# A change to a kernel

A Trainium2 kernel in Tile. Each change is traced through the code before it is run; then its result is given, and at the end why.

## The inputs

From the reference program:

~~~python
D_MODEL = 2048
BATCH = 1
SEQ = 512
DEPTH = 1
DEC_BATCH = 8
DEC_SEQ = 4
PAST_LEN = 2048
PAGE_SIZE = 128
A_HEADS = 8
A_KV_HEADS = 4
A_HEAD_DIM = 128
A_WIDTH = A_HEADS * A_HEAD_DIM
A_KV_WIDTH = A_KV_HEADS * A_HEAD_DIM
IDX_HEADS = 16
IDX_DIM = 64
TOPK_MAX = 256
Q_BLOCK = 128
ROPE_THETA = 10000.0
CHUNK = 128
B_GROUPS = 8
B_GROUP_DIM = 128
B_WIDTH = B_GROUPS * B_GROUP_DIM
N_MEM = 256
M_HEADS = 4
M_HEAD_DIM = 256
M_WIDTH = M_HEADS * M_HEAD_DIM
EPS = 1e-6
SPLIT_SIZES = (A_WIDTH, A_KV_WIDTH, A_KV_WIDTH, IDX_HEADS * IDX_DIM, IDX_DIM, IDX_HEADS, A_WIDTH,
               B_WIDTH, B_WIDTH, B_WIDTH,
               M_WIDTH, M_WIDTH,
               D_MODEL, D_MODEL, D_MODEL)
D_IN = sum(SPLIT_SIZES)
kernel_name = "hybrid_dsa_chunkmlp_memxattn_step"
_gather_rows = jax.vmap(lambda rows, idx: rows[idx])
_first_inputs = setup_inputs
_narrow_inputs = setup_inputs
~~~

The reference program's inputs, by name, type and shape:

~~~text
x_prompt: float32 [1, 512, 2048]
x_sample: float32 [8, 4, 2048]
cache_k: float32 [160, 128, 4, 128]
cache_v: float32 [160, 128, 4, 128]
cache_kidx: float32 [160, 128, 64]
cache_mem_k: float32 [8, 256, 4, 256]
cache_mem_v: float32 [8, 256, 4, 256]
page_table: int32 [8, 16]
mem_prompt: float32 [1, 256, 2048]
g_pre: float32 [2048]
w_in: float32 [2048, 15440]
g_q: float32 [128]
g_k: float32 [128]
g_mq: float32 [256]
g_mk: float32 [256]
g_mem: float32 [2048]
w_mem_kv: float32 [2048, 2048]
g_sgu: float32 [1024]
w_s: float32 [8, 128, 128]
b_s: float32 [8, 128]
w_pa: float32 [1024, 2048]
w_pb: float32 [1024, 2048]
w_pc: float32 [1024, 2048]
w_out: float32 [2048, 2048]
~~~

## The kernel

This version passes the check below. Parts that the changes do not touch are left out, as marked.

~~~python
from collections import deque
from contextlib import ExitStack
import concourse.bass as bass
import concourse.tile as tile
from concourse import mybir
from concourse._compat import with_exitstack
F32 = mybir.dt.float32
F32R = mybir.dt.float32r
BF16 = mybir.dt.bfloat16
I32 = mybir.dt.int32
U32 = mybir.dt.uint32
AF = mybir.ActivationFunctionType
# ... lines 13 to 41 left out
C_AG, C_BU, C_BV, C_BG, C_CQ, C_CG, C_RA, C_RB, C_RC = (
# ... lines 43 to 56 left out
        self.ready, self.used, self.by, self.tags = {}, {}, {}, {}
# ... lines 58 to 209 left out
):
    nc = tc.nc
    flow = Flow()
    V, S, G, PE, SP = (Engine(flow, e, k) for e, k in (
# ... lines 214 to 254 left out
        return flow.tile(small, shape, dt, name, bufs=bufs)
# ... lines 256 to 265 left out
    G.memset(warm, 0.0)
    S.activation(warm, warm, AF.Identity, scale=1.0)
    G.memset(ident, 0.0)
    G.affine_select(out=ident, in_=ident, pattern=[[-1, 128]], compare_op=OP.not_equal,
# ... lines 270 to 281 left out
        V.tensor_scalar(i, v.bitcast(I32), 1, None, op0=OP.logical_shift_right)
# ... lines 283 to 291 left out
    def either():
        return G if flow.sooner(pm[0]) else V
# ... lines 294 to 327 left out
    class Weights:
# ... lines 329 to 367 left out
        def adds(self):
            for i, (key, add) in enumerate(self.steps):
# ... lines 370 to 373 left out
                (ta, k), (tb, _) = self.tiles[a], self.tiles[b]
                yield due(ta, tb)
                s = self.sums.take(key)
                either().tensor_tensor(s, ta, tb, op=op)
# ... lines 378 to 534 left out
    def have(*names):
        return lambda: all(n in flags for n in names)
# ... lines 537 to 663 left out
    def mem_unit(c):
# ... lines 665 to 667 left out
        def emit(z, h, hl):
            for kk in range(n):
                kt = h * n + kk
                while "mem%d" % (kt // 4) not in flags:
                    yield have("mem%d" % (kt // 4))
                for t in range(2):
                    a = [m[:, kt, t * 128:(t + 1) * 128] for m in memT]
                    mm3(z[:, t, :], a, (hl[0][:, kk, :], hl[1][:, kk, :]), start=kt == 0, stop=kt == KT - 1)
                    yield
        def done(z):
            mos = []
            for t in range(2):
                mo = flow.tile(ep, [128, 512], F32, "mo", bufs=3)
                S.activation(mo, z[:, t, :], AF.Identity, scale=flags["memrs%d" % t])
                mos.append(mo)
            mem_jobs.append((c, mos))
        return Unit(parts, emit, done, after=have("mem"))
    jobs = deque()
    live = [0]
    mpool.update(z=zpool, r=lambda: flow.tile(zpool, [128, T], F32, "rz", bufs=1))
    def zfree():
        return live[0] < NZ
    def keep_z(job, m=128):
        def done(z):
            zc = flow.tile(mpool["z"], [128, T], F32, "zc", bufs=NZ)
            S.copy(halves(zc[:m]), z[:m])
            live[0] += 1
            jobs.append(job(zc))
        return done
    def r_done(n, f):
        def done(z):
            sg = mpool["r"]()
            S.activation(halves(sg), z, AF.Sigmoid)
            SP.dma_start(r_d[n][f * 128:(f + 1) * 128, :], sg)
        return done
    def in_unit(c0, job, m=128):
        return columns(w_in, c0, m, KT, h_rhs, keep_z(job, m), zfree)
    r_list = deque((n, c0, f) for n, c0 in (("b", C_RB), ("c", C_RC), ("a", C_RA)) for f in range(KT))
    def r_unit():
        n, c0, f = r_list.popleft()
        return columns(w_in, c0 + f * 128, 128, KT, h_rhs, r_done(n, f))
    pool2 = {}
    zlive, zmade = deque(), []
    def h_block(name):
        return *blocks[name], have("T3") if name == "T3" else None
    def pair(cols, done, cond=None):
        return Pair(w_in, cols, KT, h_block, lambda: [zring() for _ in range(2)], done, cond)
    def zring():
        t = flow.tile(pool2["ev"], [128, T], F32, "zc", bufs=4)
        zlive.append(t.tensor.name)
        zmade.append(t.tensor.name)
        return t
    def zfree2():
        return not any(n in zlive for n in zmade[-4:-2])
    def r_pair():
        fs = [r_list.popleft() for _ in range(2)]
        def done(i, d):
            n, _, f = fs[i]
            S.activation(d, d, AF.Sigmoid)
            SP.dma_start(r_d[n][f * 128:(f + 1) * 128, :], d)
            zlive.remove(d.tensor.name)
        return pair([c0 + f * 128 for _, c0, f in fs], done)
    def job_pair(c0, g, job):
        def done(i, d):
            live[0] += 1
            jobs.append(job(g + i)(d))
        return pair([c0 + (g + i) * 128 for i in range(2)], done)
    def drop(zc):
        live[0] -= 1
        if zc.tensor.name in zlive:
            zlive.remove(zc.tensor.name)
    mem_units = [mem_unit(c) for c in range(4)]
    in_units = []
    JOB = {}
    def late(name, *a):
        def job(zc):
            yield from JOB[name](zc, *a)
        return job
    for h in range(4):
        for dt in range(2):
            in_units.append(in_unit(C_CQ + (2 * h + dt) * 128, late("cq", h, dt)))
    for m in range(8):
        in_units.append(in_unit(C_AQI + m * 128, late("qi", m)))
    in_units.append(in_unit(C_AKI, late("ki"), 80))
    for g in range(4):
# ... lines 753 to 761 stand in the diff
    turn_units = [r_unit() for _ in range(NT)]
    fast_units = []
    for g in range(0, 8, 2):
        fast_units.append(job_pair(C_BU, g, lambda g: late("bu", g)))
        fast_units.append(job_pair(C_BG, g, lambda g: late("bg", g)))
    for f in range(0, 8, 2):
        fast_units.append(job_pair(C_CG, f, lambda f: late("gate", f, oc_d, gc_d, "oc", "matt3")))
    for f in range(0, 8, 2):
        fast_units.append(job_pair(C_AG, f, lambda f: late("gate", f, oa_d, ga_d, "oa", "att3")))
    while r_list:
        fast_units.append(r_pair())
    FO = {n: range(KT) for n in "bc"}
    FO["a"] = [h * 8 + k for k in range(8) for h in range(2)]
    o_parts = {}
    mT = []
    mstate = {}
    def o_rhs(n):
        return lambda k: o_parts[n, k]
    def o_ready(n):
        return lambda k: lambda: (n, k) in o_parts
    def o_over():
        freed[0] += 1
    freed = [0]
    def merge_done(n, f):
        def done(z):
            mstate["evac"](n, f, z)
        return done
    merge_units = []
    for n, w in (("b", w_pb), ("c", w_pc), ("a", w_pa)):
        for i, f in enumerate(FO[n]):
            merge_units.append(columns(w, f * 128, 128, 8, o_rhs(n), merge_done(n, f),
                                       ready=o_ready(n) if i == 0 else None, over=o_over if i == KT - 1 else None))
    out_units = [columns(w_out, f * 128, 128, KT, lambda k: (mT[0][:, k, :], mT[1][:, k, :]),
                         (lambda f: lambda z: mstate["out"](f, z))(f)) for f in range(2)]
    def out_pair(f):
        return Pair(w_out, [(f + i) * 128 for i in range(2)], KT, h_block, lambda: mstate["dest"](),
                    lambda i, d: outq.append((f + i, d)))
    outq = deque()
    last_units = [out_pair(f) for f in range(2, KT, 2)]
    early_units = mem_units
    for u in early_units + in_units + turn_units + fast_units + merge_units + out_units + last_units:
        u.add()
    weights.raws.add(wp, NRAW)
    weights.his.add(wp, NW)
    weights.los.add(wp, NW)
    weights.his.add(ep, 4, "whi2")
    weights.los.add(ep, 4, "wlo2")
    span2 = fast_units[0].first, merge_units[0].first
    def only(i):
        if i < in_units[0].first:
            return None
        return None if span2[0] <= i < span2[1] or i >= last_units[0].first else (wp,)
    weights.only = only
    class Until:
        def __init__(self, gen):
            self.gen, self.wait, self.over = gen, None, False
        def phase(self, limit):
            while not self.over and not limit():
                w = self.wait
                if w is not None and callable(w):
                    yield lambda: limit() or w()
                    if limit():
                        return
                elif w is not None:
                    yield w
                try:
                    self.wait = next(self.gen)
                except StopIteration:
                    self.over = True
    streams = [Until(g()) for g in (weights.loads, weights.adds, weights.casts, weights.subs)]
    def wphase(name):
        return [s.phase(lambda: name in ended) for s in streams]
    ended = {}
    def phase_main(units, name):
        yield from project(units)
        ended[name] = 1
    flow.run(phase_main(early_units, "mem"), [early_stream(), x_fetch(), mem_stream()] + wphase("mem"))
    for r in (weights.his, weights.los):
        r.drop(ep)
    early.close()
    keep, tpool, rpool, kpool, apool, spool = (pool(n) for n in ("keep", "tpool", "rpool", "kpool", "apool", "spool"))
    def TP_(name="tp", dt=F32):
        return flow.tile(mpool["tp"], [128, T], dt, name, tag="tp", bufs=4)
    mpool["tp"] = tpool
    def KK(name="kk", dt=F32R, n=512):
        return flow.tile(kpool, [128, T], dt, name, tag="kk", bufs=8)[:, :n]
    def PT(name="pt", dt=F32):
        return flow.tile(apool, [128, 512], dt, name, tag="pt", bufs=4)
    def PH(name="ph", dt=F32R):
        return flow.tile(apool, [128, 512], dt, name, tag="ph", bufs=4)
    def OT(name="ot"):
        return flow.tile(apool, [128, 256], F32, name, tag="ot", bufs=2)
    def TS(name="ts", dt=F32):
        return flow.tile(spool, [128, 512], dt, name, tag="ts", bufs=5)
    def RP(name="rp"):
        return flow.tile(rpool, [128, 2 * T], F32, name, tag="rp", bufs=2)
    def K1(shape, name, dt=F32):
        return flow.tile(keep, shape, dt, name)
    def v4(ap, a=4):
        return ap[:, :512].rearrange("p (a b) -> p a b", a=a)
    kih, kil = K1([128, T], "kih", F32R), K1([128, T], "kil", F32R)
    wT = K1([128, 5, 16], "wT")
    ssq = K1([128, 5, 8], "ssq")
    cms = K1([128, 4, 4], "cms")
    selbs = K1([128, 1280], "selb")
    selb = [selbs[:, o:o + n] for o, n in ((1152, 128), (0, 256), (768, 384), (256, 512))]
    wz = K1([128, 4, NS], "wz", F32R)
    sidx = K1([64, 256], "sidx", U32)
    gidx = K1([128, 2, NS], "gidx", U32)
    smask = K1([128, 2, NS], "smask")
    nmask = K1([128, 2, NS], "nmask")
    kTs = K1([128, 4, NS], "kTs")
    hd = K1([128, 2052], "hold")
    sc, best = hd[:64, :1028], hd[:64, 1796:]
    sTv, pnv, oaSv = hd[:, :512], hd[:NS, 512:768], hd[:, 768:1024]
    qsv = qi_d.rearrange("(j d) t -> d j t", d=64)
    kcols = k_prompt.rearrange("b s h d -> (b s) (h d)").rearrange("(t p) c -> p t c", p=128)
    vcols = v_prompt.rearrange("b s h d -> (b s) (h d)").rearrange("(t p) c -> p t c", p=128)
    bvd = bv_d[:TP, :].rearrange("(t p) c -> p t c", p=128)
    tab = {}
    def rope_rows(src, blk, cos, sin, p):
        sw = TP_("sw")
        for b in range(p // blk):
# ... lines 885 to 891 stand in the diff
        tp = yield from psum("pp")
        tr(tp[:NS, :n], src[:n, TP:])
        yield due(tp)
        o = sm([NS, 128], "orow2", bufs=3)
        S.copy(o[:, :n], tp[:NS, :n])
        yield due(o)
        return o[:, :n]
    def prompt_tr(src, n=128):
        tp = yield from psum("pp")
        for t in range(4):
            tr(tp[:, t * n:(t + 1) * n], src[:n, t * 128:(t + 1) * 128])
        yield due(tp)
        return tp[:, :4 * n].rearrange("p (t c) -> p t c", t=4)
    def job_qi(zc, m):
        yield due(zc)
        yield from rope_rows(zc, 32, tab["cosi"], tab["sini"], 128)
        yield due(zc)
        SP.dma_start(qi_d[m * 128:(m + 1) * 128, :], zc)
        live[0] -= 1
        if m == 7:
            flags["qi"] = 1
    def job_ki(zc):
        yield due(zc)
        wi = TP_("wi")
        S.activation(wi[:16], zc[64:80], AF.Identity, scale=0.03125)
        yield from rope_rows(zc, 32, tab["cosi"], tab["sini"], 64)
        V.tensor_copy(zc[64:128], zc[:64])
        split_from(kih, kil, zc)
        tp = yield from psum("pp")
        for t in range(4):
            tr(tp[:, t * 16:(t + 1) * 16], wi[:16, t * 128:(t + 1) * 128])
        tr(tp[:NS, 64:80], wi[:16, TP:])
        yield due(tp)
        V.tensor_copy(wT[:, :4, :], tp[:, :64].rearrange("p (t j) -> p t j", t=4))
        V.tensor_copy(wT[:NS, 4, :], tp[:NS, 64:80])
        yield due(wT)
        SP.dma_start(w_d, wT[:NS, 4, :])
        flags["ki"] = 1
        tp = yield from prompt_tr(zc, 64)
        o = TP_("orow")
        ov = o[:, :256].rearrange("p (t c) -> p t c", t=4)
        S.copy(ov, tp)
        yield due(o)
        SP.dma_start(kidx_prompt.rearrange("b (t p) d -> p (b t) d", p=128), ov)
        o = yield from sample_tr(zc, 64)
        SP.dma_start(kidx_sample.rearrange("b t d -> (b t) d"), o)
        live[0] -= 1
    def rope_table(g):
        t = RP("rtab")[:, :1024].rearrange("p (k t c) -> p k t c", k=4, t=4)
        cs = TP_("cs")[:, :512].rearrange("p (i t c) -> p i t c", i=2, t=4)
        for i in range(2):
            SP.dma_start(cs[:, i], rope_tab[2 + i, :TP, :64].rearrange("(t p) c -> p t c", p=128))
        gb = sm([128, 128], "gb128", bufs=1)
        bcast(gb, g, 128)
        yield due(cs, gb)
        for k, (i, o) in enumerate(((0, 0), (1, 64), (0, 64), (1, 0))):
            V.tensor_mul(t[:, k], cs[:, i], gb[:, None, o:o + 64].to_broadcast([128, 4, 64]))
        return t
    def norm_rope(zc, tb):
        tp = yield from prompt_tr(zc)
        y = v4(TP_("y"))
        S.copy(y, tp)
        ss = sm([128, 4], "ss4", bufs=2)
        for t in range(4):
            S.activation(junk_a, y[:, t, :], AF.Square, accum_out=ss[:, t:t + 1])
        yield due(ss)
        r = rsqrt(ss, 128, 128, 4)
        for t in range(4):
            V.tensor_scalar(y[:, t, :], y[:, t, :], r[:, t:t + 1], None, op0=OP.mult)
# ... lines 961 to 967 stand in the diff
        V.tensor_add(o[:, :, 64:], o[:, :, 64:], u[:, :, 64:])
        yield due(o)
        return o
    def rows4(d):
        return d.rearrange("(t p) c -> p t c", p=128)
    def job_k(zc, g):
        if g == 0:
            tab["q"] = yield from rope_table(g_q)
            tab["k"] = yield from rope_table(g_k)
        yield due(zc)
        o2 = yield from sample_tr(zc)
        SP.dma_start(raw_d[:, 1024 + g * 128:1024 + (g + 1) * 128], o2)
        o = yield from norm_rope(zc, tab["k"])
        live[0] -= 1
        SP.dma_start(kcols[:, :, g * 128:(g + 1) * 128], o)
        SP.dma_start(rows4(k_d)[:, :, g * 128:(g + 1) * 128], o)
    def job_v(zc, g):
        yield due(zc)
        o2 = yield from sample_tr(zc)
        SP.dma_start(v_sample.rearrange("b s h d -> (b s) (h d)")[:, g * 128:(g + 1) * 128], o2)
        SP.dma_start(vs_d[:, g * 128:(g + 1) * 128], o2)
        tp = yield from prompt_tr(zc)
        live[0] -= 1
        o = v4(TP_("vrow"))
        S.copy(o, tp)
        yield due(o)
        SP.dma_start(vcols[:, :, g * 128:(g + 1) * 128], o)
        SP.dma_start(rows4(v_d)[:, :, g * 128:(g + 1) * 128], o)
    def job_q(zc, h):
        yield due(zc)
        o2 = yield from sample_tr(zc)
        SP.dma_start(raw_d[:, h * 128:(h + 1) * 128], o2)
        o = yield from norm_rope(zc, tab["q"])
        live[0] -= 1
        SP.dma_start(rows4(q_d)[:, :, h * 128:(h + 1) * 128], o)
        if h % 2:
            flags["kvq%d" % (h // 2)] = 1
    def job_cq(zc, h, dt):
        yield due(zc)
        o2 = yield from sample_tr(zc)
        SP.dma_start(cqr_d[:, (2 * h + dt) * 128:(2 * h + dt + 1) * 128], o2)
        tp = yield from prompt_tr(zc)
        for t in range(4):
            S.activation(junk_a, tp[:, t, :], AF.Square, accum_out=ssc[dt][:, t:t + 1])
        SP.dma_start(cq_d[(2 * h + dt) * 128:(2 * h + dt + 1) * 128, :], zc[:, :TP])
        live[0] -= 1
        if dt:
            ss = sm([128, 4], "ssc", bufs=1)
            V.tensor_add(ss, ssc[0], ssc[1])
            r = rsqrt(ss, 256, 128, 4)
            V.tensor_scalar(cms[:, h, :], r, SC, None, op0=OP.mult)
            flags["cq%d" % h] = 1
    ssc = [K1([128, 4], "ssc%d" % i) for i in range(2)]
    def job_bv(zc, g):
        yield due(zc)
        gc = slice(g * 128, (g + 1) * 128)
        o2 = yield from sample_tr(zc)
        SP.dma_start(bv_d[TP:, gc], o2)
        S.activation(junk_a[:NS], o2, AF.Square, accum_out=ssq[:NS, 4, g:g + 1])
        tp = yield from prompt_tr(zc)
        live[0] -= 1
        o = v4(TP_("bvrow"))
        S.copy(o, tp)
        for t in range(4):
            S.activation(junk_a, o[:, t, :], AF.Square, accum_out=ssq[:, t, g:g + 1])
        yield due(o)
        SP.dma_start(bvd[:, :, gc], o)
        if g == 7:
            flags["bv"] = 1
    mix = {}
    def job_bu(zc, g):
        yield have("mix%d" % g)
        mix[g] = s = TP_("mix")
        SP.dma_start(s, mix_d[g * 128:(g + 1) * 128, :])
        yield due(zc, s)
        V.tensor_mul(s, zc, s)
        drop(zc)
    def silu_times(zc, o, dst):
        sg = TP_("sg")
        S.activation(sg, zc, AF.Sigmoid)
# ... lines 1048 to 1056 left out
    def job_gate(zc, f, o_d, g_d, *ready):
        yield have(*ready)
# ... lines 1059 to 1063 left out
    JOB.update(qi=job_qi, ki=job_ki, k=job_k, v=job_v, q=job_q, cq=job_cq, bv=job_bv, bu=job_bu, bg=job_bg,
# ... lines 1065 to 1077 left out
    def page_rows():
# ... lines 1079 to 1084 left out
        G.iota(pio, pattern=[[0, 1]], base=0, channel_multiplier=1)
        V.tensor_scalar(pio, pio, 7, None, op0=OP.bitwise_and)
        piof = sm([128, 1], "piof", bufs=1)
        V.tensor_scalar(piof, pio, 4.0, None, op0=OP.mult)
        ptf = sm([128, 8], "ptf", bufs=1)
        V.tensor_scalar(ptf, ptb, 32.0, piof, op0=OP.mult, op1=OP.add)
# ... lines 1091 to 1095 left out
    def sample_index():
# ... lines 1097 to 1100 left out
        def fetch(n):
            if n < len(order):
                c, pr = order[n]
                kg = TS("kg")
                for e in range(2):
                    G.indirect_dma_start(out=kg[:, e * 256:(e + 1) * 256], out_offset=None, in_=kidx_rows,
# ... lines 1107 to 1110 left out
        G.memset(own, 1.0)
        G.affine_select(out=own, in_=own, pattern=[[128, 4], [-16, NS]], compare_op=OP.is_ge, fill=0.0,
                        base=0, channel_multiplier=1)
        G.affine_select(out=own, in_=own, pattern=[[-128, 4], [16, NS]], compare_op=OP.is_ge, fill=0.0,
                        base=15, channel_multiplier=-1)
        nb = sm([NS, NS], "nb", bufs=1)
        G.memset(nb, 0.0)
        G.affine_select(out=nb, in_=nb, pattern=[[-4, 8], [-1, 4]], compare_op=OP.is_ge, fill=MASKED,
                        base=0, channel_multiplier=1)
        G.affine_select(out=nb, in_=nb, pattern=[[4, 8], [0, 4]], compare_op=OP.is_ge, fill=MASKED,
# ... lines 1121 to 1123 left out
        yield have("qi", "ki")
# ... lines 1125 to 1132 left out
        V.tensor_scalar(wcol, wcol, 0.0, 2.0, op0=OP.is_ge, op1=OP.mult)
# ... lines 1134 to 1218 left out
    def prompt_index():
        G.memset(selb[0], 0.0)
        G.affine_select(out=selb[0], in_=selb[0], pattern=[[-1, 128]], compare_op=OP.is_ge, fill=-1e30,
# ... lines 1222 to 1232 left out
        for n, (blk, j0) in enumerate(order):
# ... lines 1234 to 1260 left out
            if j0 == 12:
                G.affine_select(out=acc[:, blk * 128:], in_=acc[:, blk * 128:], pattern=[[-1, 128]],
# ... lines 1263 to 1266 left out
    def prompt_choice():
        for blk in range(1, 4):
            yield have("pidx%d" % blk)
# ... lines 1270 to 1291 left out
        V.tensor_scalar(p_ap, p_ap, ri, None, op0=OP.mult)
    def attend(g):
        yield have("kvq%d" % g, "sel1", "sel2", "sel3", "bv")
# ... lines 1295 to 1361 left out
    def mem_attend(h):
# ... lines 1363 to 1368 left out
        yield have("cq%d" % h)
# ... lines 1370 to 1433 left out
            yield due(*ots)
            for dt in range(2):
                SP.dma_start(oc_d[(2 * h + dt) * 128:(2 * h + dt + 1) * 128, b2 * 256:(b2 + 1) * 256], ots[dt])
        flags["matt%d" % h] = 1
    def mixing():
        gs_b, bs_b = (RP(n)[:, :1024].rearrange("p (g c) -> p g c", g=8) for n in ("gs_b", "bs_b"))
        bcast(gs_b.rearrange("p g c -> p (g c)"), g_sgu, 1024)
        bcast(bs_b.rearrange("p g c -> p (g c)"), b_s, 1024)
        vrs = sm([128, 8], "vrs", bufs=1)
        yield have("bv")
        yield due(ssq)
        for p, t0, t1 in ((128, 0, 4), (NS, 4, 5)):
            ss = sm([128, 4], "ssb", bufs=1)
            V.tensor_reduce(ss[:p, :t1 - t0], ssq[:p, t0:t1, :], axis=AX.X, op=OP.add)
            V.tensor_copy(vrs[:p, t0:t1], rsqrt(ss[:p, :t1 - t0], 1024, p, t1 - t0))
        cvs = chunk_v_sample.rearrange("b t g d -> (b t) (g d)")
        spread = sm([4, 8, 4], "spread", bufs=1)
        V.tensor_copy(spread, ident[:4, None, :4].to_broadcast([4, 8, 4]))
        own = sm([NS, 8, 4], "own", bufs=1)
        G.memset(own, 1.0)
        G.affine_select(out=own, in_=own, pattern=[[-4, 8], [0, 4]], compare_op=OP.is_ge, fill=0.0,
                        base=0, channel_multiplier=1)
        G.affine_select(out=own, in_=own, pattern=[[4, 8], [0, 4]], compare_op=OP.is_ge, fill=0.0,
                        base=3, channel_multiplier=-1)
        got = {}
        def fetch(g):
            if g < 8:
                gc = slice(g * 128, (g + 1) * 128)
                vr, v2, wt = v4(PT("vr")), sm([NS, 128], "v2", bufs=2), PT("wt")[:, :128]
                SP.dma_start(vr, bvd[:, :, gc])
                SP.dma_start(v2, bv_d[TP:, gc])
                SP.dma_start(wt, w_s[g])
                got[g] = vr, v2, wt
        fetch(0)
        for g in range(8):
            gc = slice(g * 128, (g + 1) * 128)
            vr, v2, wt = got.pop(g)
            yield due(vr, v2, wt, gs_b, bs_b)
            G.affine_select(out=wt, in_=wt, pattern=[[-1, 128]], compare_op=OP.is_ge, fill=0.0,
                            base=0, channel_multiplier=1)
            fetch(g + 1)
            for t in range(4):
                V.scalar_tensor_tensor(vr[:, t, :], vr[:, t, :], vrs[:, t:t + 1], gs_b[:, g, :],
                                       op0=OP.mult, op1=OP.mult)
            V.scalar_tensor_tensor(v2, v2, vrs[:NS, 4:5], gs_b[:NS, g, :], op0=OP.mult, op1=OP.mult)
            vn = v4(PH("vnh")), v4(PH("vnl"))
            split_from(vn[0], vn[1], vr)
            vns = [sm([NS, 128], "vns%d" % i, F32R, 2) for i in range(2)]
            split_from(vns[0], vns[1], v2)
            SP.dma_start(cvs[:, gc], v2)
            yield due(wt)
            tp = yield from psum("pa")
            tr(tp[:, :128], wt)
            yield due(tp)
            wh, w4 = PH("wh"), sm([4, 4], "w4", bufs=2)
            S.copy(w4, tp[:4, :4])
            split_from(wh[:, :128], wh[:, 128:256], tp[:, :128])
            yield due(w4)
            s2 = yield from psum("pa")
            PE.matmul(s2[:NS, 64:68], spread.rearrange("p b q -> p (b q)"), w4, start=True, stop=True)
            yield due(s2)
            ws4 = sm([NS, 8, 4], "ws4", bufs=2)
            V.tensor_mul(ws4, s2[:NS, None, 64:68].to_broadcast([NS, 8, 4]), own)
            split_from(wh[:NS, 256:288], wh[:NS, 288:320], ws4.rearrange("p b q -> p (b q)"))
            yield due(wh, vn[1])
            s = yield from psum("pa")
            for t in range(4):
                mm3(s[:, t * 128:(t + 1) * 128], [x[:, t, :] for x in vn], (wh[:, :128], wh[:, 128:256]))
            mm3(s2[:, :NS], vns, (wh[:NS, 256:288], wh[:NS, 288:320]))
            yield due(s2)
            out = KK("mix", F32, T)
            V.tensor_add(out[:, :512].rearrange("p (n q) -> p n q", n=4), s.rearrange("p (n q) -> p n q", n=4),
                         bs_b[:, g, None, :].to_broadcast([128, 4, 128]))
            V.tensor_add(out[:, 512:].rearrange("p (n q) -> p n q", n=8),
                         s2[:, :NS].rearrange("p (n q) -> p n q", n=8),
                         bs_b[:, g, None, :4].to_broadcast([128, 8, 4]))
            yield due(out)
            SP.dma_start(mix_d[gc, :], out)
            flags["mix%d" % g] = 1
        flags["mixed"] = 1
# ... lines 1514 to 1520 stand in the diff
        for h in range(4):
            yield from mem_attend(h)
    def sample_choice():
        yield have("sidx")
        yield due(sc)
        for r in range(32):
            m8 = best[:, r * 8:(r + 1) * 8]
            V.max(out=m8, in_=sc)
            yield idle(A1)
            V.max_index(out=sidx[:, r * 8:(r + 1) * 8], in_max=m8, in_values=sc)
            yield idle(A1)
            if r < 31:
                V.match_replace(out=sc, in_to_replace=m8, in_values=sc, imm_value=TAKEN)
                yield idle(A1)
        yield have("oc")
        s6 = [t[:NS, i * 256:(i + 1) * 256] for t in (TS("loc"), TS("loc"), TS("loc")) for i in range(2)]
        pgf, off, row, eq, pgu, key = s6[0], s6[1], s6[2], s6[3], s6[4].bitcast(U32), s6[5]
        V.tensor_copy(row, best[32:, ::-1])
        V.tensor_scalar(off, sidx[32:, ::-1], 1024.0, None, op0=OP.add)
        V.tensor_copy(key, sidx[:NS])
        V.tensor_tensor(eq, best[:NS], row, op=OP.is_ge)
        V.tensor_sub(key, key, off)
        V.tensor_mul(key, key, eq)
        V.tensor_add(key, key, off)
        yield idle(A1)
        V.tensor_copy(sidx[:NS], key)
        V.tensor_scalar(pgu, sidx[:NS], 7, None, op0=OP.logical_shift_right)
        V.tensor_scalar(sidx[:NS], sidx[:NS], 127, None, op0=OP.bitwise_and)
        V.tensor_copy(pgf, pgu)
        V.tensor_copy(off, sidx[:NS])
        ptq = sm([NS, 16], "ptq", I32, 1)
        SP.dma_start(ptq, bass.AP(tensor=page_table.tensor, offset=page_table.offset, ap=[[16, 8], [0, 4], [1, 16]]))
        yield due(ptq)
        ptqf = sm([NS, 16], "ptqf", bufs=1)
        V.tensor_copy(ptqf, ptq)
        for p in range(16):
            V.tensor_scalar(row if p == 0 else eq, pgf, float(p), ptqf[:, p:p + 1], op0=OP.is_equal, op1=OP.mult)
            if p:
                V.tensor_add(row, row, eq)
            yield idle(2.0)
        V.scalar_tensor_tensor(row, row, 128.0, off, op0=OP.mult, op1=OP.add)
        V.tensor_scalar(eq, pgf, 16.0, -1e30, op0=OP.is_equal, op1=OP.mult)
        for dst, rw in ((gidx, row), (smask, eq)):
            yield due(rw)
            tp = yield from psum("ps")
            for h in range(2):
                tr(tp[:, h * NS:(h + 1) * NS], rw[:, h * 128:(h + 1) * 128])
            yield due(tp)
            V.tensor_copy(dst, tp[:, :2 * NS].rearrange("p (h i) -> p h i", h=2))
        add = sm([NS, 4], "add4", bufs=1)
        for t in range(4):
            V.scalar_tensor_tensor(junk(NS, 256), key, float(2048 + t), key, op0=OP.is_equal, op1=OP.mult,
                                   accum_out=add[:, t:t + 1])
        V.tensor_scalar(add, add, 1.0, -1e30, op0=OP.is_lt, op1=OP.mult)
        nm = sm([NS, NS], "nm32", bufs=1)
        V.tensor_copy(nm.rearrange("p (b t) -> p b t", b=8), add[:, None, :].to_broadcast([NS, 8, 4]))
        G.affine_select(out=nm, in_=nm, pattern=[[-4, 8], [0, 4]], compare_op=OP.is_ge, fill=-1e30,
                        base=0, channel_multiplier=1)
        G.affine_select(out=nm, in_=nm, pattern=[[4, 8], [0, 4]], compare_op=OP.is_ge, fill=-1e30,
                        base=3, channel_multiplier=-1)
        yield due(nm)
        SP.dma_start(nm_d, nm)
        for gq in range(2):
            src = nm_d[gq * 16:(gq + 1) * 16, :]
            SP.dma_start(nmask[:, gq, :], bass.AP(tensor=src.tensor, offset=src.offset, ap=[[NS, 16], [0, 8], [1, NS]]))
    def dots(k_ap, q_ap, dst, heads, width):
        for h in range(heads):
            V.scalar_tensor_tensor(junk(128, width), k_ap(h), 1.0, q_ap(h), op0=OP.mult, op1=OP.mult, accum_out=dst(h))
    def cache_rows(cache):
        return cache.rearrange("n s h d -> (n s) (h d)")
    def fours(n):
        if n % 2:
            return [TS("v4") for c in range(4)]
        return [t[:, e * 512:(e + 1) * 512] for t in (RP("v4"), RP("v4")) for e in range(2)]
    def sample_norm(src_d, heads, hd, g, dsts, rope, then=None, TS=TS):
        gb = TS("gbs")[:NS, :hd]
        bcast(gb, g, hd, NS)
        per = 512 // hd
        for c in range(0, heads, per):
            x = TS("snr")[:NS]
# ... lines 1601 to 1660 left out
    def out_features(o, pick, TS=TS):
        oc = TS("oc")[:, :512]
        S.copy(oc, o)
        yield due(oc)
        tp = yield from psum("ps")
        for k in range(4):
            tr(tp[:, k * 128:(k + 1) * 128], oc[:, k * 128:(k + 1) * 128])
# ... lines 1668 to 1671 left out
    def sample_work():
        yield have("kvq3", "cq3", "bv")
# ... lines 1674 to 1678 left out
        G.memset(qz, 0.0)
# ... lines 1680 to 1695 left out
        def kfetch(n):
            if n < 2 * NS:
                kgat[n] = TS("kgat")
                G.indirect_dma_start(out=kgat[n], out_offset=None, in_=cache_rows(cache_k),
# ... lines 1700 to 1720 left out
        def vfetch(n):
            if n < 16:
                vfour[n] = fours(n)
                for c in range(4):
                    G.indirect_dma_start(out=vfour[n][c], out_offset=None, in_=cache_rows(cache_v),
                                         in_offset=bass.IndirectOffsetOnAxis(
                                             ap=gidx[:, n % 2, n // 2 * 4 + c:n // 2 * 4 + c + 1], axis=0))
        yield have("mixed")
# ... lines 1729 to 1731 left out
        for p_ in pz:
            G.memset(p_, 0.0)
# ... lines 1734 to 1763 left out
    def cross_stream():
# ... lines 1765 to 1769 left out
        yield have("cq3")
        yield from sample_norm(cqr_d, 4, 256, g_mq, (cqs_d,), None, TS=KF)
# ... lines 1772 to 1808 left out
        yield have("sidx")
        pzc = hold["pzc"]
        G.memset(pzc, 0.0)
# ... lines 1812 to 1837 left out
        flags["oc"] = 1
    pm[0] = PI
    flow.run(phase_main(in_units, "in"),
# ... lines 1841 to 1986 left out
    def x_sums():
# ... lines 1988 to 1998 left out
        for c in range(4):
            yield have(*["x%d" % (h * 8 + 2 * c + k) for h in range(2) for k in range(2)])
# ... lines 2001 to 2007 left out
        yield have("merged")
# ... lines 2009 to 2067 left out
def _rope_tables():
# ... lines 2069 to 2071 left out
    for i, half in ((0, 32), (2, 64)):
        freq = np.float32(10000.0) ** (-np.arange(half, dtype=np.float32) / np.float32(half))
        ang = pos[:, None] * freq[None, :]
        c, s = np.cos(ang), np.sin(ang)
# ... lines 2076 to 2100 left out
~~~

## The check

Each version is built for the chip and then run in the instruction-level simulator with its race detector on. The run must end, and the outputs must be finite and agree with the reference within bounds. A version can fail by a data race, a semaphore race, a deadlock, NaN or inf, wrong values, a read of memory that it has not written, or a refusal by the build. The simulator fills memory that was never written with NaN and refuses most reads of bytes that still belong to an earlier tile. Tile gives a tile its slot at its first write; tiles of one tag take their slots in the order in which the code first writes them, while other ready work may be reordered; a deadlock over slots is found when the kernel is built.

## Change 1, to the kernel above

~~~diff
--- before.py
+++ after.py
@@ -753,9 +753,9 @@
         in_units.append(in_unit(C_AK + g * 128, late("k", g)))
         in_units.append(in_unit(C_AV + g * 128, late("v", g)))
         in_units.append(in_unit(C_AQ + 2 * g * 128, late("q", 2 * g)))
+        in_units.append(in_unit(C_BV + 2 * g * 128, late("bv", 2 * g)))
         in_units.append(in_unit(C_AQ + (2 * g + 1) * 128, late("q", 2 * g + 1)))
-    for g in range(8):
-        in_units.append(in_unit(C_BV + g * 128, late("bv", g)))
+        in_units.append(in_unit(C_BV + (2 * g + 1) * 128, late("bv", 2 * g + 1)))
     in_units[0].cond = lambda: zfree() and "h" in flags
     while len(r_list) > 48 - NI:
         in_units.append(r_unit())
@@ -885,7 +885,7 @@
             o, i = b * blk, (b ^ 1) * blk
             S.copy(sw[o:o + blk], src[i:i + blk])
         V.tensor_mul(src[:p], src[:p], cos[:p])
-        G.tensor_mul(sw[:p], sw[:p], sin[:p])
+        V.tensor_mul(sw[:p], sw[:p], sin[:p])
         yield due(sw)
         V.tensor_add(src[:p], src[:p], sw[:p])
     def sample_tr(src, n=128):
@@ -961,7 +961,7 @@
         o, u = v4(TP_("yo")), v4(TP_("yu"))
         V.tensor_mul(o[:, :, :64], y[:, :, :64], tb[:, 0])
         V.tensor_mul(u[:, :, :64], y[:, :, 64:], tb[:, 1])
-        G.tensor_mul(u[:, :, 64:], y[:, :, :64], tb[:, 3])
+        V.tensor_mul(u[:, :, 64:], y[:, :, :64], tb[:, 3])
         V.tensor_mul(o[:, :, 64:], y[:, :, 64:], tb[:, 2])
         V.tensor_sub(o[:, :, :64], o[:, :, :64], u[:, :, :64])
         yield due(u)
@@ -1514,7 +1514,7 @@
     def att_stream():
         yield from sample_index()
         yield from prompt_index()
-        yield have("oc")
+        yield have("oc", "kvq3", "bv")
         yield from mixing()
         for g in range(4):
             yield from attend(g)
~~~

### Trace

1. The diff, hunk by hunk.
- Hunk 1: the eight `bv` units move into the `g` loop. Touches the order of `in_units` and `jobs`, tags `zc`, `tp` (bufs=4), `orow2` (bufs=3), `ssq`, `bv_d`, flags `bv` and `kvq*`.
- Hunk 2: in `rope_rows`, the multiply of `sw[:p]` by `sin[:p]` moves from `G` to `V`.
- Hunk 3: in `norm_rope`, the multiply into `u[:, :, 64:]` moves from `G` to `V`. Touches `y`, `u`, `tb[:, 3]`.
- Hunk 4: `att_stream` waits for `kvq3` and `bv` besides `oc` before `mixing()`. Touches tag `rp` (bufs=2).

2. Hunk 1, coverage. g=0 gives k0, v0, q0, bv0, q1, bv1. g=2 gives k2, v2, q4, bv4, q5, bv5. g=3 gives k3, v3, q6, bv6, q7, bv7. The bv indices 0 to 7 each appear once with column `C_BV + index * 128`, so the unit count before the `r_unit()` fill is unchanged.

3. Is `flags["bv"]` still set after all eight writes? `jobs.append(job(zc))` fills a deque in unit order, and bv7 is still the last bv unit. The loop that drains `jobs` is left out. `if g == 7` follows that job's `SP.dma_start(bvd[:, :, gc], o)`. The reads `ssq[:p, t0:t1, :]` stand after `have("bv")` and cover columns 0 to 7, each written by `accum_out=ssq[..., g:g + 1]`.

4. Does `tab["q"]` exist for its first reader? `job_k` with `g == 0` builds both tables, and k0 still leads the group. `kvq3` is still set by q7 at `h % 2`, now one unit before bv7.

5. Does the interleave overrun tag `tp`? `job_bv` takes one tile, `bvrow`, written by `S.copy(o, tp)` and last read by its own DMA. `norm_rope` takes y, yo, yu. Sequence for g=0, after the two `cs` tiles: y, yo, yu (k0), vrow, y, yo, yu (q0), bvrow, y, yo, yu (q1), bvrow. At most three tiles of one job live together, within four slots. Each first write waits only on readers from an earlier job, and those readers need no later job. `orow2` takes one tile per job, read inside that job. `live[0] -= 1` still runs once per unit.

6. Hunk 2, legality. Both operands are fp32 SBUF slices from partition 0, with p = 128 for `qi` and 64 for `ki`. The neighbouring `V.tensor_mul(src[:p], src[:p], cos[:p])` has the same form. The Trainium skill, page "VectorE: DVE Perf Modes", ties the hang and the NCC_IBIR297 refusal to two SBUF inputs with different start partitions; here both start at 0. `sw` is written by the `S.copy` blocks for `b in range(p // blk)`: four blocks of 32 for p=128, two for p=64, so all of `sw[:p]` is written first.

7. Hunk 2, ordering. The multiply and `V.tensor_add(src[:p], src[:p], sw[:p])` are now a read after write on one engine. That same page warns that the drain does not make such a pair safe without a semaphore. The kernel writes no semaphores by hand; both instructions access the tile `sw`, and Tile derives the wait from that access history. The bodies of `Engine` and `due` are left out.

8. Hunk 3. Output `u[:, :, 64:]` is [128, 4, 64], inputs `y[:, :, :64]` and `tb[:, 3]` are [128, 4, 64], all SBUF from partition 0. `tb[:, 3]` is written by `rope_table` at k=3. `u[:, :, :64]` and `u[:, :, 64:]` are disjoint. `y` was last written by the `V.tensor_scalar` loop, before this line. The reader is `V.tensor_add(o[:, :, 64:], o[:, :, 64:], u[:, :, 64:])`, later on V. The product stays fp32.

9. Hunk 4, slots of `rp`. The two `rtab` tiles fill both slots. `gs_b` and `bs_b` take them at the `bcast` writes that open `mixing`, before its own `have("bv")`. The last table readers are k3 and q7. If the `bcast` were traced before q7, it would wait for the release of a table while later jobs still had to read it. The new `have("oc", "kvq3", "bv")` places it after q7, whose `norm_rope` returns before `flags["kvq3"] = 1`. Both tables have all readers traced by then.

10. Can the new wait starve? `kvq3` and `bv` come from `job_q` and `job_bv`, which contain no `have` and need nothing from `mixing` or `attend`. `oc` comes from `cross_stream`, whose printed waits are `cq3` and `sidx`. `job_bu` waits for `mix%d` but belongs to `fast_units`, queued after all `in_units`. `mixing` already waited on `bv`, which in the old order came after `kvq3`, so only the two `bcast` calls are delayed. The users of `RP` through `fours` sit in `sample_work` after `have("kvq3", "cq3", "bv")`; part of that body is left out.

11. Weighing. No printed line yields an unwritten read, an illegal operand or a slot cycle. The riskiest access is the first write of `gs_b` and `bs_b` into the slots of the rope tables, now read later than before; `yield have("oc", "kvq3", "bv")` closes it. The remaining exposure is the shifted interleaving of streams on shared tags in the unprinted parts, where a slot deadlock could arise. The forecast is that the version passes.

Verdict before the run: it passes the check (chance of passing: 85 in 100).

### Result

The version passed the check.

## Why change 1 passed

A near version deadlocked:

~~~text
DeadlockException: Deadlock detected!
Tile bs_b_8689 (needed by I-8691, InstDMACopy from kernel.py::50) is waiting for a slot of tag 'rp' of pool 'rpool' (bufs=2); all of that tag's slots are held by gs_b_8688, rtab_4406.
If the tiles on a line above must be live at the same time, raise bufs= for their tag or give some of them another tag.
  line 2097, in kernel: with _tile.TileContext(nc) as tc:
~~~

From that version to this one:

~~~diff
--- before.py
+++ after.py
@@ -1515,5 +1515,5 @@
         yield from sample_index()
         yield from prompt_index()
-        yield have("oc")
+        yield have("oc", "kvq3", "bv")
         yield from mixing()
         for g in range(4):
~~~

The weak place is tag `rp` with `bufs=2`. `job_k` fills both slots with `rtab` tiles, whose last printed readers are k3 and q7. `mixing` then takes two more tiles, `gs_b` and `bs_b`, and writes them by `bcast` before its own `have("bv")`. The rule comes from the code and the message: when all slots of its tag are held, a tile gets one only when an earlier tile of that tag is released, after all its readers.

`yield have("oc", "kvq3", "bv")` holds both writes until q7's `norm_rope` has returned. With `yield have("oc")` the near version stopped as the message says: `bs_b_8689` waits for a slot held by `gs_b_8688` and `rtab_4406`. One table was released and the other was not. It is likely `tab["q"]`, with a `job_q` reader traced after the waiting copy. The message names neither the table nor the rest of the cycle.

`yield have("oc")` also stands in the kernel before the change, which passed. There q7 ran before all eight bv units; the interleave puts seven of them, bv0 to bv6, ahead of it. Likely only that order let `kvq3` come before `oc`, as no printed wait ties them. A wait on `kvq3` alone: not run. On the chip: not run.

The trace in hindsight. Step 9 decided it and named the tag and tiles of the near version's message.

Step 5 is false in "waits only on readers from an earlier job": k0 takes five `tp` tiles (`cs`, `cs`, y, yo, yu) for four slots, so `yu` waits on a tile of its own job. That is harmless, since `rope_table` reads `cs` first.

Step 6 ("both start at 0") rested on the unprinted `tab["sini"]`. Steps 3, 5, 7 and 10 rested on the left-out job loop, `Engine`, `due` and stream bodies. The result settles the doubt of step 11: no slot deadlock arose in the unprinted parts in this build.

To carry over. When a reordering moves the last reader of a tile later, find the next tile of that tag that needs its slot, and check that a wait on that reader's flag stands before the new tile's first write.
